# A change to a kernel

A Trainium2 kernel in Tile. Each change is traced through the code before it is run; then its result is given, and at the end why.

## The inputs

From the reference program:

~~~python
D_MODEL = 2048
BATCH = 1
SEQ = 256
DEPTH = 1
CONV_WIDTH = D_MODEL // 2
CONV_KERNEL = 31
SSM_WIDTH = D_MODEL // 2
SSM_GROUP = 16
SSM_GROUPS = SSM_WIDTH // SSM_GROUP
SSM_STATE = 64
N_BRANCHES = 2
IN_WIDTH = 2 * CONV_WIDTH + SSM_WIDTH + N_BRANCHES * D_MODEL
PEER_HEADS = 8
PEER_KEYS = 128
PEER_EXPERTS = PEER_KEYS * PEER_KEYS
PEER_QDIM = 256
PEER_HALF = PEER_QDIM // 2
PEER_TOPK = 16
PEER_TOKEN_BLOCK = 128
RMS_EPS = 1e-6
LN_EPS = 1e-5
DT_MIN = 1e-3
DT_MAX = 1e-1
DEPTH_2 = 2
CHUNK = 64
N_MIXERS = 2
EPS = 1e-6
A_HEADS = 16
A_HEAD_DIM = 128
A_INNER = A_HEADS * A_HEAD_DIM
CONV_K = 4
B_HEADS = 16
B_HEAD_DIM = 128
B_INNER = B_HEADS * B_HEAD_DIM
LEFT_CHUNKS = 8
BAND = (LEFT_CHUNKS + 1) * CHUNK
REL_CLIP = 256
_drawn_inputs = setup_inputs
def setup_inputs(seed=0):
    out = dict(first_inputs(seed))
    for name, value in second_inputs(seed + 1).items():
        if name != "x":
            out[name + "_2"] = value
    return out
def setup_inputs(seed=0):
    import zlib
    import numpy as np
    out = dict(_drawn_inputs(seed))
    spreads = {}
    factors = {'b_gate': 6.134,
     'conv_ln_b': 4.147,
     'ssm_a_re': 8.0,
     'ssm_b_re': 2.775,
     'ssm_b_im': 2.827,
     'ssm_c_re': 2.778,
     'ssm_c_im': 2.892,
     'norm_w_2': 3.129,
     'a_out_norm_w_2': 5.368,
     'b_q_norm_w_2': 8.0,
     'b_k_norm_w_2': 8.0}
    for name, (base, spread) in spreads.items():
        noise = np.random.default_rng([zlib.crc32(name.encode()), seed]).standard_normal(out[name].shape)
        drawn = base * np.exp(spread * noise) if base else spread * noise
        out[name] = __import__('jax').numpy.asarray(drawn.astype(out[name].dtype))
    for name, factor in factors.items():
        out[name] = (out[name] * factor).astype(out[name].dtype)
    return out
~~~

## The kernel

This version passes the check below. Parts that the changes do not touch are left out, as marked.

~~~python
import math
from contextlib import ExitStack
import numpy as np
import concourse.bass as bass
import concourse.tile as tile
from concourse import mybir
from concourse.masks import make_identity
F32 = mybir.dt.float32
F32R = mybir.dt.float32r
I32 = mybir.dt.int32
U32 = mybir.dt.uint32
AF = mybir.ActivationFunctionType
ALU = mybir.AluOpType
AX = mybir.AxisListType
# ... lines 15 to 21 stand in the diff
OHB = 4
GSTEP = 2
DSTEP = 4
LAG = 6
DELAY = 26
# ... lines 27 to 32 stand in the diff
MAGIC = 1.5 * 2.0**23
TWO_PI = 6.2831845
VEC = {}
_off = 0
for _n, _w in (("mix", 16), ("ffn", 16), ("fin", 16), ("na", 16), ("nb", 16), ("bgate", 32),
# ... lines 38 to 41 left out
NVEC = _off
class Side:
    def __init__(self):
        self.q = []
    def add(self, gen):
        self.q.append(gen)
    def step(self, n=1, after=None):
        if after is not None and self.q:
# ... lines 50 to 52 left out
        for _ in range(n):
            while self.q:
                try:
                    next(self.q[0])
# ... lines 57 to 61 left out
    def drain(self):
        while self.q:
            self.step()
# ... lines 65 to 67 left out
    def tile(self, shape, dt, name):
        return self.pool.tile(shape, dt, name=name, tag="e")
class K:
    def __init__(self, ctx, tc, I, O, stop=None):
        self.ctx, self.tc, self.nc, self.I, self.O = ctx, tc, tc.nc, I, O
        self.stop = stop
        nc = self.nc
        self.const = ctx.enter_context(tc.tile_pool(name="const", bufs=1))
        self.rawp = ctx.enter_context(tc.tile_pool(name="raw", bufs=3))
        self.xop = ctx.enter_context(tc.tile_pool(name="xop", bufs=1))
        self.dram = ctx.enter_context(tc.tile_pool(name="scr", bufs=1, space=DRAM))
# ... lines 79 to 81 left out
        self.vecs = c.tile([P, NVEC], F32, name="vecs")
        nc.sync.dma_start(self.vecs, I["vecs"])
        self.ident = c.tile([P, P], F32, name="ident")
        make_identity(nc, self.ident)
        self.ones = c.tile([P, P], F32, name="ones")
        nc.gpsimd.memset(self.ones, 1.0)
    def vec(self, name, i=0):
        o, w = VEC[name]
        return self.vecs[:, o + i : o + i + 1]
    def streams(self, ctx, name, width, bufs):
        tc = self.tc
# ... lines 93 to 102 stand in the diff
            wh = self.hp.tile([P, n], F32R, name="wh")
            wl = self.lp.tile([P, n], F32R, name="wl")
            with self.tc.high_priority(PRI):
                nc.scalar.copy(wh, r)
                self.mark = nc.vector.tensor_tensor(out=wl, in0=r, in1=wh.bitcast(F32), op=ALU.subtract)
            for q in range(0, n, P):
                yield wh[:, q : q + P], wl[:, q : q + P]
    def gemm(self, ps, pieces, xh, xl, between=None):
        nc = self.nc
        last = 8 * len(pieces) - 1
        k = 0
        for src in pieces:
            for wh, wl in self.load_split(src):
                nc.tensor.matmul(ps, lhsT=wh, rhs=xh[:, k, :], start=k == 0, stop=False)
                nc.tensor.matmul(ps, lhsT=wh, rhs=xl[:, k, :], start=False, stop=False)
                nc.tensor.matmul(ps, lhsT=wl, rhs=xh[:, k, :], start=False, stop=k == last)
                k += 1
                if between is not None:
                    next(between, None)
    def rsqrt(self, pool, v, shape, name, out=None):
        nc = self.nc
        si = pool.tile(shape, I32, name=name + "_si")
        nc.vector.tensor_scalar(out=si, in0=v.bitcast(I32), scalar1=1, scalar2=None, op0=ALU.logical_shift_right)
        yi = pool.tile(shape, I32, name=name + "_yi")
        nc.vector.tensor_scalar(out=yi, in0=si, scalar1=-1.0, scalar2=float(0x5F3759DF), op0=ALU.mult, op1=ALU.add)
        y = yi.bitcast(F32)
        t = si.bitcast(F32)
        for k in range(3):
            nc.vector.tensor_tensor(out=t, in0=y, in1=y, op=ALU.mult)
            nc.vector.scalar_tensor_tensor(out=t, in0=t, scalar=-0.5, in1=v, op0=ALU.mult, op1=ALU.mult)
            o = out if (out is not None and k == 2) else y
# ... lines 134 to 139 stand in the diff
        V.tensor_scalar(out=n, in0=f, scalar1=1.0 / math.log(2.0), scalar2=MAGIC, op0=ALU.mult, op1=ALU.add)
        V.tensor_scalar(out=n, in0=n, scalar1=-MAGIC, scalar2=None, op0=ALU.add)
        hi = 0.693359375
        V.scalar_tensor_tensor(out=f, in0=n, scalar=-hi, in1=f, op0=ALU.mult, op1=ALU.add)
        V.scalar_tensor_tensor(out=f, in0=n, scalar=hi - math.log(2.0), in1=f, op0=ALU.mult, op1=ALU.add)
        V.tensor_scalar(out=p, in0=f, scalar1=1.0 / 5040, scalar2=1.0 / 720, op0=ALU.mult, op1=ALU.add)
# ... lines 146 to 148 left out
        V.tensor_scalar(out=n.bitcast(I32), in0=n, scalar1=127.0, scalar2=2.0**23, op0=ALU.add, op1=ALU.mult)
        V.tensor_tensor(out=out, in0=p, in1=n, op=ALU.mult)
    def first(self):
        tc = self.tc
        with ExitStack() as ctx:
            E = ctx.enter_context
            self.big = E(tc.tile_pool(name="big", bufs=3))
            self.half = E(tc.tile_pool(name="half", bufs=2))
            with ExitStack() as c2:
                self.streams(c2, "w", *W1)
                self.gps = c2.enter_context(tc.tile_pool(name="gps", bufs=3, space=PSUM))
                with ExitStack() as c3:
                    self.ips = c3.enter_context(tc.tile_pool(name="ips", bufs=5, space=PSUM))
# ... lines 162 to 166 left out
    def operand(self):
        t = self.xop.tile([P, 8192], F32, name="X", tag="X")
        return self.pair(t, KT)
# ... lines 170 to 175 left out
    def pair(self, t, nk):
        n = nk * T
        xh = t[:, :n].bitcast(F32R).rearrange("p (k t) -> p k t", k=nk)
        xl = t[:, n : 2 * n].bitcast(F32R).rearrange("p (k t) -> p k t", k=nk)
        return xh, xl
    def mixers(self):
        nc, tc, I = self.nc, self.tc, self.I
        with ExitStack() as ctx:
# ... lines 184 to 235 stand in the diff
            nc.sync.dma_start(dw, I["conv_w"])
            nc.gpsimd.tensor_scalar(out=dw, in0=dw, scalar1=0.5, scalar2=None, op0=ALU.mult)
            nc.gpsimd.memset(glu[:, :, 0:30], 0.0)
            for j in range(8):
                pa = block(j)
                a = sm.tile([P, T], F32, name="ca")
                evict(a, pa)
                pg = block(8 + j)
                g = sm.tile([P, T], F32, name="cg")
                evict(g, pg)
                nc.scalar.activation(g, g, AF.Tanh, scale=0.5)
                nc.vector.scalar_tensor_tensor(out=glu[:, j, 30:], in0=g, scalar=1.0, in1=a, op0=ALU.add, op1=ALU.mult)
# ... lines 248 to 257 stand in the diff
            hb = c1.tile([P, 32], F32, name="hb")
            nc.gpsimd.tensor_scalar(out=hb, in0=self.vecs[:, ob : ob + 32], scalar1=0.5, scalar2=None, op0=ALU.mult)
            for j in range(32):
                ps = block(24 + j)
                g = sm.tile([P, T], F32, name="gg")
                evict(g, ps)
                nc.scalar.activation(gt[:, j, :], g, AF.Tanh, scale=0.5, bias=hb[:, j : j + 1])
# ... lines 265 to 272 stand in the diff
                nc.vector.scalar_tensor_tensor(out=gt[:, j, :], in0=gt[:, j, :], scalar=1.0, in1=ps, op0=ALU.add, op1=ALU.mult)
                side.step(STEP[4])
            side.drain()
# ... lines 276 to 280 left out
            for j in range(8):
                nc.scalar.copy(zh[:, j, :], y[:, j, :])
                nc.vector.tensor_tensor(out=zl[:, j, :], in0=y[:, j, :], in1=zh[:, j, :].bitcast(F32), op=ALU.subtract)
            bm = self.big_tile("bm")
            mh, ml = self.pair(bm, KT)
            for j in range(16):
                pv = self.gps.tile([P, 512], F32, name="g", tag="g")[:, :T]
                self.gemm(pv, [I["ssm_w_val"][j, 0]], zh, zl)
                pg = self.gps.tile([P, 512], F32, name="g", tag="g")[:, :T]
                self.gemm(pg, [I["ssm_w_gate"][j, 0]], zh, zl)
                tg = sm.tile([P, T], F32, name="tg")
                nc.scalar.activation(tg, pg, AF.Tanh, scale=0.5)
# ... lines 293 to 295 left out
                nc.vector.scalar_tensor_tensor(out=m, in0=gt[:, j, :], scalar=2.0, in1=tg, op0=ALU.mult, op1=ALU.add)
                nc.scalar.copy(mh[:, j, :], m)
                nc.vector.tensor_tensor(out=ml[:, j, :], in0=m, in1=mh[:, j, :].bitcast(F32), op=ALU.subtract)
# ... lines 299 to 304 stand in the diff
                    xr = xp.tile([P, 2, T], F32, name="xr")
                    nc.sync.dma_start(xr, I["xT"][:, j : j + 2, :])
                ps = self.gps.tile([P, 512], F32, name="g", tag="g")[:, :T]
                self.gemm(ps, [I["w_out"][j, 0], I["w_out"][j, 1]], mh, ml)
                x1 = sm.tile([P, T], F32, name="x1")
                nc.vector.scalar_tensor_tensor(out=x1, in0=ps, scalar=0.25, in1=xr[:, j % 2, :], op0=ALU.mult, op1=ALU.add)
                self.split_norm(sm, x1, self.vec("ffn", j), self.fh[:, j, :], self.fl[:, j, :], acc, j)
# ... lines 312 to 314 left out
            self.facc = acc
    def split_norm(self, sm, x, g, xh, xl, acc, j):
        self.split(x, g, xh, xl)
        self.square_sum(sm, x, acc, j)
    def split(self, x, g, xh, xl):
        nc = self.nc
        nc.scalar.activation(xh, x, AF.Copy, scale=g)
        nc.vector.scalar_tensor_tensor(out=xl, in0=x, scalar=g, in1=xh.bitcast(F32), op0=ALU.mult, op1=ALU.subtract)
    def square_sum(self, sm, x, acc, j):
        nc = self.nc
        if j == 0:
            nc.scalar.activation(acc, x, AF.Square)
        else:
            sq = sm.tile([P, T], F32, name="sq")
            nc.scalar.activation(sq, x, AF.Square)
            nc.vector.tensor_tensor(out=acc, in0=acc, in1=sq, op=ALU.add)
    def ssm_params(self, c1, cc, sp):
        nc, I = self.nc, self.I
        G = 32
        n = [0]
        def tl(w):
            a = sp[:, n[0] : n[0] + w]
            n[0] += w
            return a
        par = tl(3 * G).rearrange("p (k g) -> p k g", k=3)
        nc.sync.dma_start(par, I["ssm_par"])
        cm = tl(2 * G * 16).rearrange("p (k g h) -> p k g h", k=2, g=G)
        nc.sync.dma_start(cm, I["ssm_c"])
        are, aim, ldt = par[:, 0, :], par[:, 1, :], par[:, 2, :]
        V = nc.vector
        dt = tl(G)
        self.exp(dt, ldt, tl(G), tl(G), tl(G))
        zr = tl(G)
        V.tensor_tensor(out=zr, in0=are, in1=dt, op=ALU.mult)
        r = c1.tile([P, G], F32, name="ssm_r")
        self.exp(r, zr, tl(G), tl(G), tl(G))
        f = tl(G)
        V.tensor_tensor(out=f, in0=aim, in1=dt, op=ALU.mult)
        V.tensor_scalar(out=f, in0=f, scalar1=1.0 / (2.0 * math.pi), scalar2=None, op0=ALU.mult)
        k = tl(G)
        V.tensor_scalar(out=k, in0=f, scalar1=MAGIC, scalar2=-MAGIC, op0=ALU.add, op1=ALU.add)
        f2 = c1.tile([P, G], F32, name="ssm_f")
        V.tensor_tensor(out=f2, in0=f, in1=k, op=ALU.subtract)
# ... lines 358 to 367 stand in the diff
        V.scalar_tensor_tensor(out=ab, in0=f, scalar=-1.0, in1=f, op0=ALU.mult, op1=ALU.max)
        nc.scalar.activation(si, f, AF.Sin, scale=TWO_PI)
        nc.scalar.activation(co, ab, AF.Sin, scale=-TWO_PI, bias=self.hpi)
        nr, ni = tl(G), tl(G)
        V.tensor_tensor(out=nr, in0=r, in1=co, op=ALU.mult)
        V.tensor_scalar(out=nr, in0=nr, scalar1=-1.0, scalar2=None, op0=ALU.add)
        V.tensor_tensor(out=ni, in0=r, in1=si, op=ALU.mult)
        den, t0 = tl(G), tl(G)
        V.tensor_tensor(out=den, in0=are, in1=are, op=ALU.mult)
        V.tensor_tensor(out=t0, in0=aim, in1=aim, op=ALU.mult)
        V.tensor_tensor(out=den, in0=den, in1=t0, op=ALU.add)
        V.reciprocal(out=den, in_=den)
        kr, ki = tl(G), tl(G)
        V.tensor_tensor(out=kr, in0=nr, in1=are, op=ALU.mult)
        V.tensor_tensor(out=t0, in0=ni, in1=aim, op=ALU.mult)
        V.tensor_tensor(out=kr, in0=kr, in1=t0, op=ALU.add)
        V.tensor_tensor(out=kr, in0=kr, in1=den, op=ALU.mult)
        V.tensor_tensor(out=ki, in0=ni, in1=are, op=ALU.mult)
        V.tensor_tensor(out=t0, in0=nr, in1=aim, op=ALU.mult)
        V.tensor_tensor(out=ki, in0=ki, in1=t0, op=ALU.subtract)
        V.tensor_tensor(out=ki, in0=ki, in1=den, op=ALU.mult)
        a1 = tl(G * 16).rearrange("p (g h) -> p g h", g=G)
# ... lines 390 to 396 stand in the diff
            s = slice(64 * h, 64 * h + 64)
            d = slice(16 * h, 16 * h + 16)
            V.tensor_tensor(out=cc[s, :, 0, d], in0=a1[s], in1=a2[s], op=ALU.subtract)
            V.scalar_tensor_tensor(out=cc[s, :, 1, d], in0=a1[s], scalar=-1.0, in1=a2[s], op0=ALU.mult, op1=ALU.add)
        V.tensor_tensor(out=a1, in0=cm[:, 0], in1=kib, op=ALU.mult)
        V.tensor_tensor(out=a2, in0=cm[:, 1], in1=krb, op=ALU.mult)
        for h in range(2):
# ... lines 404 to 415 stand in the diff
            return a.rearrange("p (k t) -> p k t", k=n) if n > 1 else a
        xs = [area(wk, i, 1) for i in range(4)]
        tabs = [area(wk, 4 + 2 * i) for i in range(4)]
        t1s, t2s = (area(wk, 12), area(wb, 0)), (area(wk, 14), area(wb, 2))
        def tables(g):
            x, t = xs[g % 4], tabs[g % 4]
# ... lines 422 to 430 stand in the diff
            yield
        def scan(g):
            j, q = g // 4, g % 4
# ... lines 434 to 437 left out
            cos = t[:, 0:1, :].to_broadcast([P, 2, T])
            sin = t[:, 1:2, :].to_broadcast([P, 2, T])
            bu = self.ips.tile([P, 512], F32, name="bu", tag="i").rearrange("p (k t) -> p k t", k=2)
# ... lines 441 to 449 left out
            V.tensor_tensor(out=t1[:, 1, :], in0=t1[:, 1, :], in1=t2[:, 0, :], op=ALU.subtract)
            yield
            rb = r[:, g : g + 1].to_broadcast([P, T])
# ... lines 453 to 459 left out
        def outp(g, yp):
# ... lines 461 to 463 left out
            for n, (kind, rhs) in enumerate(((0, t1[:, 0, :]), (2, t1[:, 1, :]), (2, t2[:, 0, :]), (1, t2[:, 1, :]))):
                nc.tensor.matmul(yo, lhsT=cc[:, g, kind, :], rhs=rhs, start=n == 0, stop=n == 3, tile_position=(0, 32 * q))
        yp = None
        yield from weave([tables(0), tables(1)])
        for g in range(0, 32, 2):
            if g % 4 == 0:
                yp = self.ips.tile([P, 512], F32, name="yp", tag="i")[:, :T]
            nx = [tables(g + 2), tables(g + 3)] if g < 30 else []
            yield from weave([scan(g), scan(g + 1)] + nx)
            outp(g, yp)
            outp(g + 1, yp)
            if g % 4 == 2:
# ... lines 476 to 483 stand in the diff
                for j in js:
                    if k == 0:
                        V.tensor_scalar(out=cy[:, j, :], in0=glu[:, j, 0:T], scalar1=dw[:, j, 0:1], scalar2=self.vec("cb", j), op0=ALU.mult, op1=ALU.add)
# ... lines 487 to 508 stand in the diff
            nc.scalar.activation(cy[:, j, :], cy[:, j, :], AF.Silu, scale=self.vec("lng", j), bias=self.vec("lnb", j))
# ... lines 510 to 523 stand in the diff
    def gps_tile(self):
        return self.gps.tile([P, 512], F32, name="g", tag="g")[:, :T]
    def experts_in(self):
        nc, tc, I = self.nc, self.tc, self.I
        V = nc.vector
        with ExitStack() as ctx:
            E = ctx.enter_context
            self.ips = E(tc.tile_pool(name="ip2", bufs=1, space=PSUM))
# ... lines 532 to 543 stand in the diff
            sk = bs[:, 4096:6144].rearrange("p (k n) -> p k n", k=16)
            nc.sync.dma_start(sk, I["sub_keys"])
            side = Side()
            bt = self.big_tile("btk")
# ... lines 548 to 550 left out
            tk = self.topk(sc, bt, ijg, iota)
            def score(k, q):
                pq = self.ips.tile([P, 512], F32, name="pq", tag="i")[:, :T].rearrange("p (h n) -> p h n", h=2)
                for h in range(2):
                    nc.tensor.matmul(pq[:, h, :], lhsT=q[:, h * P : h * P + P], rhs=sk[:, k, :], start=True, stop=True)
                nc.scalar.copy(sc[:, :, k, :], pq)
                if k % 2 == 1:
                    side.add(tk(k // 2))
            q = None
            for k in range(16):
                ps = self.gps_tile()
# ... lines 562 to 567 stand in the diff
            score(15, q)
            side.add(tk(8))
            w = [self.big_tile("w0").rearrange("p (c t) -> p c t", c=32)]
            op = E(tc.tile_pool(name="oh", bufs=OHB))
            G = 0
            for c in range(P):
                gate = None
                if c > 31 and G < 32 and (c - 32) % GSTEP == 0:
                    gate = self.gates(op, wps, ijg, iota, w, G, c)
                ps = self.gps_tile()
                self.gemm(ps, [I["peer_u"][c, 0], I["peer_u"][c, 1]], xh, xl, gate)
                if gate is not None:
                    for _ in gate:
                        pass
                    G += 1
                g = sm.tile([P, T], F32, name="gg")
                V.tensor_tensor(out=g, in0=ps, in1=rstd, op=ALU.mult)
                d = self.expert(w, c)
                n = 8 * G
# ... lines 587 to 591 left out
                side.step(TSTEP, (self, self.mark))
                if c == 31:
                    side.drain()
# ... lines 595 to 599 left out
    def topk(self, sc, bt, ijg, iota):
        nc = self.nc
        V = nc.vector
        off = [0]
        def area(n):
            a = bt[:, off[0] : off[0] + n]
# ... lines 606 to 615 left out
        def head(e):
# ... lines 617 to 633 left out
            for h in range(2):
                a = top[:, h, e, 0, :].unsqueeze(2).to_broadcast([P, 16, 16])
                b = top[:, h, e, 1, :].unsqueeze(1).to_broadcast([P, 16, 16])
# ... lines 637 to 650 left out
        def last():
# ... lines 652 to 666 left out
            V.tensor_tensor(out=ex, in0=bb, in1=bb[:, :, 0:1].to_broadcast([P, 16, 16]), op=ALU.subtract)
# ... lines 668 to 671 left out
            V.tensor_tensor(out=ex, in0=ex, in1=su.unsqueeze(2).to_broadcast([P, 16, 16]), op=ALU.mult)
# ... lines 673 to 675 left out
            it = iota[:, 0:16].unsqueeze(1).unsqueeze(1).to_broadcast([P, 4, 16, 16])
            for c, sel in ((0, af), (1, bf)):
                for h in range(2):
                    s = sel[:, h * P : h * P + P].rearrange("p (e k) -> p e k", e=8)
                    for x in range(2):
                        e = slice(4 * x, 4 * x + 4)
                        V.tensor_tensor(out=eqs[x], in0=s[:, e, :].unsqueeze(3).to_broadcast([P, 4, 16, 16]), in1=it, op=ALU.is_equal)
                        yield
                    for x in range(2):
                        e = slice(4 * x, 4 * x + 4)
                        V.tensor_tensor(out=eqs[x], in0=eqs[x], in1=xf[:, h, e, c, :].unsqueeze(2).to_broadcast([P, 4, 16, 16]), op=ALU.mult)
# ... lines 687 to 691 left out
            for h in range(2):
                for k, src in enumerate((ij[:, 0, h, :], ij[:, 1, h, :], ex.rearrange("p g k -> p (g k)")[:, h * P : h * P + P])):
                    pt = self.ips.tile([P, 512], F32, name="pt", tag="i")[:, :P]
                    nc.tensor.transpose(pt, src, self.ident)
                    nc.scalar.copy(ijg[:, k, h * P : h * P + P], pt)
                yield
        return lambda e: head(e) if e < 8 else last()
    def gates(self, op, wps, ijg, iota, w, g, done):
        nc = self.nc
        V = nc.vector
        ps = wps.tile([P, 8, P], F32, name="wp", tag="w")
# ... lines 703 to 712 left out
        s = slice(8 * g, 8 * g + 8)
        for k, (a, n) in enumerate(((0, 32), (32, 32), (64, 32), (96, 16), (112, 16))):
# ... lines 715 to 718 left out
            if m < n:
                nc.scalar.copy(w[k][:, m:, s], pj[:, a + m : a + n, :])
    def experts_out(self):
        nc, tc, I = self.nc, self.tc, self.I
        V = nc.vector
        with ExitStack() as ctx:
            E = ctx.enter_context
            self.streams(ctx, "v", 512, 4)
            vps = E(tc.tile_pool(name="vps", bufs=8, space=PSUM))
            ap = E(tc.tile_pool(name="ap", bufs=2))
            xp = E(tc.tile_pool(name="xp2", bufs=1))
            sm = Tmp(E(tc.tile_pool(name="vsm", bufs=4)))
            side = Side()
            def finish(acc, j):
                x = xp.tile([P, 2, T], F32, name="x1r")
# ... lines 734 to 737 left out
            for g0, ng in ((0, 3), (3, 1)):
                acc = [vps.tile([P, 2, T], F32, name="va", tag="v") for _ in range(2 * ng)]
                for c in range(0, P, 2):
                    parts = []
                    for e in range(2):
                        a = self.expert(self.w, c + e)
                        ah = ap.tile([P, T], F32R, name=f"ah{e}")
                        nc.scalar.copy(ah, a)
                        al = ap.tile([P, T], F32R, name=f"al{e}")
                        V.tensor_tensor(out=al, in0=a, in1=ah.bitcast(F32), op=ALU.subtract)
                        parts.append((ah, al))
                    for g in range(ng):
                        for i, (wh, wl) in enumerate(self.load_split(I["peer_v"][c // 2, g0 + g])):
                            ah, al = parts[i // 4]
# ... lines 752 to 756 left out
                    side.step()
                for q in range(2 * ng):
                    side.add(finish(acc[q], 4 * g0 + 2 * q))
            side.drain()
    def take_x2(self, sm, x, j0):
        nc = self.nc
        if j0 == 0:
            self.xah, self.xal = self.operand()
            self.x2d = self.dram.tile([P, KT, T], F32, name="x2d")
        xg = [sm.tile([P, T], F32, name="xg") for _ in range(2)]
        for i in range(2):
# ... lines 768 to 770 left out
            nc.scalar.activation(xg[i], x[:, i, :], AF.Copy, scale=self.vec("fin", j))
            nc.sync.dma_start(self.x2d[:, j, :], xg[i])
            self.split(xg[i], self.vec("na", j), self.xah[:, j, :], self.xal[:, j, :])
        yield
        for i in range(2):
            self.square_sum(sm, x[:, i, :], self.acc2, j0 + i)
            self.square_sum(sm, xg[i], self.acc3, j0 + i)
        yield
    def ip(self):
        return self.ips.tile([P, 512], F32, name="ip", tag="i")
    def ip2(self):
        return self.ip()[:, :T].rearrange("p (k n) -> p k n", k=2)
    def second(self):
        tc = self.tc
        with ExitStack() as ctx:
            E = ctx.enter_context
            self.streams(ctx, "x", *W2)
            self.wide = E(tc.tile_pool(name="wide", bufs=1))
            self.keep = E(tc.tile_pool(name="keep", bufs=1))
            self.gps = E(tc.tile_pool(name="gps2", bufs=3, space=PSUM))
            self.ips = E(tc.tile_pool(name="ips2", bufs=5, space=PSUM))
            self.r1, self.rr = self.acc2, self.acc3
            with ExitStack() as c2:
                self.delta(c2)
            with ExitStack() as c2:
# ... lines 796 to 798 left out
            with ExitStack() as c2:
                self.attention(c2)
                self.attention_out(c2)
    def mean_square(self, sm, acc, name):
        nc = self.nc
        ss = self.ip()[:, :T]
        nc.tensor.matmul(ss, lhsT=self.ones, rhs=acc, start=True, stop=True)
# ... lines 806 to 808 left out
    def delta(self, ctx):
        nc, tc, I = self.nc, self.tc, self.I
        V, S = nc.vector, nc.scalar
        E = ctx.enter_context
        c = E(tc.tile_pool(name="dc", bufs=1))
        sm = Tmp(E(tc.tile_pool(name="dsm", bufs=16)))
# ... lines 815 to 817 left out
        w_in = I["a_w_in"]
        xh, xl = self.xah, self.xal
# ... lines 820 to 827 left out
        cw = c.tile([P, 48, 4], F32, name="dcw")
        nc.gpsimd.dma_start(cw, I["a_conv"])
        ss, v1 = self.mean_square(sm, self.acc2, "v1")
        r1, rr = self.r1, self.rr
        self.rsqrt(sm, v1, [P, T], "n1", out=r1)
        ss, v2 = self.mean_square(sm, self.acc3, "v2")
        t = tmp("t2", (P, T))
        V.tensor_tensor(out=t, in0=r1, in1=r1, op=ALU.mult)
        V.scalar_tensor_tensor(out=t, in0=ss, scalar=1.0 / 2048, in1=t, op0=ALU.mult, op1=ALU.mult)
        V.tensor_scalar(out=v2, in0=t, scalar1=1e-6, scalar2=None, op0=ALU.add)
        y = self.rsqrt(sm, v2, [P, T], "n2")
        V.tensor_tensor(out=rr, in0=r1, in1=y, op=ALU.mult)
# ... lines 840 to 854 left out
        V.tensor_tensor(out=x, in0=pab[0:H], in1=rr[0:H], op=ALU.mult)
        xb = tmp("xb", (P, T))[32 : 32 + H]
        V.tensor_tensor(out=xb, in0=pab[32 : 32 + H], in1=rr[32 : 32 + H], op=ALU.mult)
        V.tensor_scalar(out=x, in0=x, scalar1=self.vec("dtb")[0:H], scalar2=None, op0=ALU.add)
        S.activation(xb, xb, AF.Tanh, scale=0.5)
        V.tensor_scalar(out=gb[32 : 32 + H], in0=xb, scalar1=0.5, scalar2=0.5, op0=ALU.mult, op1=ALU.add)
# ... lines 861 to 863 left out
        V.scalar_tensor_tensor(out=e, in0=x, scalar=-1.0, in1=x, op0=ALU.mult, op1=ALU.min)
        self.exp(e, e, n, f, p)
        V.tensor_scalar(out=f, in0=e, scalar1=2.0, scalar2=None, op0=ALU.add)
        V.reciprocal(out=f, in_=f)
        V.tensor_tensor(out=e, in0=e, in1=f, op=ALU.mult)
        V.tensor_tensor(out=f, in0=e, in1=e, op=ALU.mult)
        V.tensor_scalar(out=p, in0=f, scalar1=1.0 / 15, scalar2=1.0 / 13, op0=ALU.mult, op1=ALU.add)
# ... lines 871 to 873 left out
        V.tensor_tensor(out=p, in0=p, in1=e, op=ALU.mult)
        V.tensor_scalar(out=x, in0=x, scalar1=0.0, scalar2=None, op0=ALU.max)
        V.scalar_tensor_tensor(out=x, in0=p, scalar=2.0, in1=x, op0=ALU.mult, op1=ALU.add)
        V.tensor_scalar(out=x, in0=x, scalar1=ea[:, 0:1], scalar2=-1.0, op0=ALU.mult, op1=ALU.mult)
        V.tensor_tensor_scan(out=gb[0:H], data0=msk, data1=x, initial=0.0, op0=ALU.mult, op1=ALU.add)
# ... lines 879 to 919 left out
        xs, xv, bb, tt = (tab[0:64, o : o + 256].rearrange("p (r s) -> p r s", r=16) for o in (5376, 5632, 5888, 6144))
# ... lines 921 to 925 left out
        def conv(blk, out):
            ps = self.gps_tile()
            self.gemm(ps, [w_in[blk, 0], w_in[blk, 1]], xh, xl)
            ci = cp.tile([P, 3 + T], F32, name="ci")
            nc.gpsimd.memset(ci[:, 0:3], 0.0)
            V.tensor_tensor(out=ci[:, 3:], in0=ps, in1=rr, op=ALU.mult)
            y = kv.tile([P, T], F32, name="cy")
            S.activation(y, ci[:, 0:T], AF.Copy, scale=cw[:, blk, 0:1])
            for k in range(1, 4):
                V.scalar_tensor_tensor(out=y, in0=ci[:, k : k + T], scalar=cw[:, blk, k : k + 1], in1=y, op0=ALU.mult, op1=ALU.add)
            S.activation(out, y, AF.Silu)
        def stage(h, k, v):
            q = hd[h]["q"]
            b = h % 4
            bt = bts[h // 4 % 2]
# ... lines 941 to 981 left out
        def batch(b):
            bt = bts[b % 2]
# ... lines 984 to 1023 left out
        def chain(h):
# ... lines 1025 to 1036 left out
            G = tmp("G")
# ... lines 1038 to 1047 left out
            vv = tmp("vv")
# ... lines 1049 to 1088 left out
        def finish(b):
            hs = slice(4 * b, 4 * b + 4)
            if not od:
                od.append(self.keep.tile([P, 16, T], F32, name="od", tag="o"))
# ... lines 1093 to 1108 left out
        side, heads = Side(), Side()
        for h in range(H):
# ... lines 1111 to 1117 left out
            if h % 4 == 3:
                heads.drain()
# ... lines 1120 to 1125 left out
        def split(h):
            if not pair:
                while "inverse" not in hd[12]:
                    side.step()
                xo = self.wide.tile([P, 8192], F32, name="xo", tag="W")
                pair.extend(self.pair(xo, KT))
            o = od[0][:, h, :]
            S.copy(pair[0][:, h, :], o)
            V.tensor_tensor(out=pair[1][:, h, :], in0=o, in1=pair[0][:, h, :].bitcast(F32), op=ALU.subtract)
# ... lines 1135 to 1149 left out
        side.drain()
        self.oh, self.ol = pair
    def delta_out(self, ctx):
        nc, tc, I = self.nc, self.tc, self.I
        V = nc.vector
        sm = Tmp(ctx.enter_context(tc.tile_pool(name="osm", bufs=8)))
        xp = ctx.enter_context(tc.tile_pool(name="oxp", bufs=2))
# ... lines 1157 to 1172 left out
    def attention(self, ctx):
        nc, tc, I = self.nc, self.tc, self.I
        V, S = nc.vector, nc.scalar
        E = ctx.enter_context
        c = E(tc.tile_pool(name="bc", bufs=1))
        sm = Tmp(E(tc.tile_pool(name="bsm", bufs=22)))
        bp = E(tc.tile_pool(name="bbp", bufs=6))
        sp = E(tc.tile_pool(name="bsp", bufs=4))
        hs = E(tc.tile_pool(name="bhs", bufs=5))
        w_in = I["b_w_in"]
        xh, xl = self.xbh, self.xbl
# ... lines 1184 to 1186 left out
        ss, v = self.mean_square(sm, self.acc4, "v4")
# ... lines 1188 to 1194 left out
        V.scalar_tensor_tensor(out=r2, in0=rT, scalar=1.0 / P, in1=rT, op0=ALU.mult, op1=ALU.mult)
        wqk = c.tile([P, 1], F32, name="wqk")
        V.tensor_scalar(out=wqk, in0=self.vec("bq"), scalar1=self.vec("bk"), scalar2=float(P) ** -0.5, op0=ALU.mult, op1=ALU.mult)
        att = self.att = c.tile([P, 16, T], F32, name="att")
        done = set()
        def head(h, q, k, v, bias):
            sq = hs.tile([P, 2, 2], F32, name="sq")
# ... lines 1202 to 1231 left out
            p0 = self.ip()[:, :384]
# ... lines 1233 to 1295 left out
        nc, tc, I = self.nc, self.tc, self.I
# ... lines 1297 to 1312 left out
def body(tc, I, O, stop=None):
# ... lines 1314 to 1318 left out
def lay(inputs):
# ... lines 1320 to 1353 left out
    for k, n in enumerate(("ssm_b_re", "ssm_b_im")):
        s = g[n][0].reshape(8, 4, 2, 64, 16)
        for q in range(4):
            for e in range(2):
                r0 = q * 32 + e * 16
# ... lines 1359 to 1379 left out
def kernel(**inputs):
# ... lines 1381 to 1384 left out
    I = {n: nc.dram_tensor(n, list(a.shape), mybir.dt.from_np(a.dtype), kind="ExternalInput").ap() for n, a in A.items()}
# ... lines 1386 to 1391 left out
~~~

## The check

Each version is built for the chip and then run in the instruction-level simulator with its race detector on. The run must end, and the outputs must be finite and agree with the reference within bounds. A version can fail by a data race, a semaphore race, a deadlock, NaN or inf, wrong values, a read of memory that it has not written, or a refusal by the build. The simulator fills memory that was never written with NaN and refuses most reads of bytes that still belong to an earlier tile. Tile gives a tile its slot at its first write; tiles of one tag take their slots in the order in which the code first writes them, while other ready work may be reordered; a deadlock over slots is found when the kernel is built.

## Change 1, to the kernel above

~~~diff
--- before.py
+++ after.py
@@ -15,7 +15,7 @@
 PSUM = bass.MemoryType.PSUM
 DRAM = bass.MemoryType.DRAM
 P = 128
-STEP = (9, 3, 3, 2, 3)
+STEP = (9, 3, 3, 4, 3)
 W1 = (1024, 2)
 W2 = (512, 4)
 PRI = None
@@ -27,6 +27,8 @@
 ZSTEP = 5
 BSTEP = 1
 NQ = 3
+CDVE = ((0, 1, 2), (3, 4))
+CPE = (5, 6, 7)
 TSTEP = 2
 T = 256
 KT = 16
@@ -93,10 +95,13 @@
         self.width = width
         self.hp = ctx.enter_context(tc.tile_pool(name=name + "h", bufs=bufs))
         self.lp = ctx.enter_context(tc.tile_pool(name=name + "l", bufs=bufs))
+    def fetch(self, src):
+        raw = self.rawp.tile([P, 1024], F32, name="raw")
+        self.nc.sync.dma_start(raw, src)
+        return raw
     def load_split(self, src):
         nc = self.nc
-        raw = self.rawp.tile([P, 1024], F32, name="raw")
-        nc.sync.dma_start(raw, src)
+        raw = src if src.space != DRAM else self.fetch(src)
         n = self.width
         for o in range(0, 1024, n):
             r = raw[:, o : o + n]
@@ -134,6 +139,28 @@
             nc.vector.scalar_tensor_tensor(out=o, in0=t, scalar=1.5, in1=y, op0=ALU.add, op1=ALU.mult)
             y = o
         return y
+    def token_sums(self, parts):
+        ps = self.ips.tile([P, 512], F32, name="ts", tag="i")[:, :T].rearrange("p (a n) -> p a n", a=2)
+        start = True
+        for x, stop in parts:
+            for a in range(2):
+                self.nc.tensor.matmul(ps[:, a, :], lhsT=x[:, a * P : a * P + P], rhs=self.ones, start=start, stop=stop and a == 1)
+                start = False
+        return ps
+    def token_rsqrt(self, pool, ps, scale, eps, name, out=None):
+        v = pool.tile([P, 2], F32, name=name + "_v")
+        self.nc.vector.tensor_scalar(out=v, in0=ps[:, :, 0], scalar1=scale, scalar2=eps, op0=ALU.mult, op1=ALU.add)
+        return self.rsqrt(pool, v, [P, 2], name, out=out)
+    def spread(self, pool, col, out):
+        nc = self.nc
+        dg = pool.tile([P, 2, P], F32, name="dg2")
+        for a in range(2):
+            nc.scalar.activation(dg[:, a, :], self.ident, AF.Copy, scale=col[:, a : a + 1])
+        ps = self.ips.tile([P, 512], F32, name="sp", tag="i")[:, :T]
+        nc.tensor.matmul(ps, lhsT=self.ones, rhs=dg.rearrange("p a n -> p (a n)"), start=True, stop=True)
+        if out is not None:
+            nc.scalar.copy(out, ps)
+        return ps
     def exp(self, out, x, n, f, p):
         V = self.nc.vector
         V.tensor_scalar(out=f, in0=x, scalar1=-87.0, scalar2=88.0, op0=ALU.max, op1=ALU.min)
@@ -184,52 +211,52 @@
             E = ctx.enter_context
             c1 = E(tc.tile_pool(name="c1", bufs=1))
             sm = Tmp(E(tc.tile_pool(name="sm", bufs=8)))
-            xp = E(tc.tile_pool(name="xp", bufs=2))
             w_in = I["w_in"]
             tc.keep_in_program_order(nc.scalar.preload_act_table_set("silu_and_others"))
             xh, xl = self.operand()
             bt = self.big_tile("bt")
             x0 = bt[:, :4096].rearrange("p (k t) -> p k t", k=KT)
-            xg = bt[:, 4096:].rearrange("p (k t) -> p k t", k=KT)
-            ss = self.ips.tile([P, 512], F32, name="ss", tag="i")[:, :T]
             o, w = VEC["mix"]
-            for q in range(4):
-                s = slice(4 * q, 4 * q + 4)
-                nc.sync.dma_start(x0[:, s, :], I["xT"][:, s, :])
-            for q in range(4):
-                s = slice(4 * q, 4 * q + 4)
-                g = self.vecs[:, o + 4 * q : o + 4 * q + 4].unsqueeze(2).to_broadcast([P, 4, T])
-                nc.vector.tensor_tensor(out=xg[:, s, :], in0=x0[:, s, :], in1=g, op=ALU.mult)
-                nc.scalar.copy(xh[:, s, :], xg[:, s, :])
-                nc.vector.tensor_tensor(out=xl[:, s, :], in0=xg[:, s, :], in1=xh[:, s, :].bitcast(F32), op=ALU.subtract)
-            for q in range(4):
-                s = slice(4 * q, 4 * q + 4)
-                nc.scalar.activation(x0[:, s, :], x0[:, s, :], AF.Square)
-                for k in range(4 * q, 4 * q + 4):
-                    nc.tensor.matmul(ss, lhsT=self.ones, rhs=x0[:, k, :], start=k == 0, stop=k == KT - 1)
-            vv = sm.tile([P, T], F32, name="vv")
-            nc.vector.tensor_scalar(out=vv, in0=ss, scalar1=1.0 / 2048, scalar2=1e-6, op0=ALU.mult, op1=ALU.add)
+            first = []
+            for q in range(8):
+                nc.sync.dma_start(x0[:, 2 * q : 2 * q + 2, :], I["xT"][:, 2 * q : 2 * q + 2, :])
+                if q in (0, 3):
+                    first.append(self.fetch(w_in[16, len(first)]))
+            def split_x():
+                for k in range(KT):
+                    self.split(x0[:, k, :], self.vec("mix", k), xh[:, k, :], xl[:, k, :])
+                    yield
             rstd = c1.tile([P, T], F32, name="rstd")
-            self.rsqrt(sm, vv, [P, T], "r0", out=rstd)
             sp = self.big_tile("sp")
             sw = self.big_tile("sw")
             u = sw[:, 0:2048].rearrange("p (k t) -> p k t", k=8)
             y = sw[:, 2048:4096].rearrange("p (k t) -> p k t", k=8)
             cc = sw[:, 4096:7168].rearrange("p (g k c) -> p g k c", g=32, k=3)
-            prm = self.ssm_params(c1, cc, sp)
             def evict(dst, ps):
                 nc.vector.tensor_tensor(out=dst, in0=ps, in1=rstd, op=ALU.mult)
             def block(n):
                 ps = self.gps.tile([P, 512], F32, name="g", tag="g")[:, :T]
                 self.gemm(ps, [w_in[n, 0], w_in[n, 1]], xh, xl)
                 return ps
-            for j in range(8):
+            xs = split_x()
+            next(xs), next(xs)
+            p0 = self.gps_tile()
+            self.gemm(p0, first, xh, xl, xs)
+            for q in range(8):
+                nc.scalar.activation(x0[:, 2 * q : 2 * q + 2, :], x0[:, 2 * q : 2 * q + 2, :], AF.Square)
+            p1 = block(17)
+            ss = self.token_sums((x0[:, k, :], k == KT - 1) for k in range(KT))
+            self.spread(sm, self.token_rsqrt(sm, ss, 1.0 / 2048, 1e-6, "r0"), rstd)
+            evict(u[:, 0, :], p0)
+            evict(u[:, 1, :], p1)
+            prm = self.ssm_params(c1, cc, sp)
+            for j in range(2, 8):
                 ps = block(16 + j)
                 evict(u[:, j, :], ps)
             cw = self.big_tile("cw")
             wk = self.half_tile("wk")
             side = Side()
-            side.add(self.ssm_scan(c1, prm, u, y, cc, wk, (sw[:, 7168:8192], cw[:, 4864:5888]), cw[:, 5888:6912]))
+            side.add(self.ssm_scan(c1, prm, u, y, cc, wk, (sw[:, 7168:8192], cw[:, 4864:5888]), cw[:, 5888:7168]))
             glu = cw[:, 0:2288].rearrange("p (k t) -> p k t", k=8)
             cy = cw[:, 2304:4352].rearrange("p (k t) -> p k t", k=8)
             dw = cw[:, 4352:4600].rearrange("p (k t) -> p k t", k=8)
@@ -248,10 +275,12 @@
                 side.step(STEP[0])
             ch, cl = self.pair(self.half_tile("cp"), 8)
             side2 = Side()
-            side2.add(self.conv(sm, glu, cy, dw, ch, cl, ((0, 1), (2, 3), (4, 5))))
-            dg = E(tc.tile_pool(name="dg", bufs=3))
+            side2.add(self.conv(glu, cy, dw, CDVE))
+            c4 = E(ExitStack())
+            dg = c4.enter_context(tc.tile_pool(name="dg", bufs=3))
             side3 = Side()
-            side3.add(self.conv_pe(dg, glu, cy, dw, (6, 7)))
+            side3.add(self.conv_pe(c1, dg, glu, cy, dw, CPE))
+            norm = self.conv_norm(sm, cy, ch, cl)
             bg = self.big_tile("bg")
             gt = bg.rearrange("p (k t) -> p k t", k=32)
             ob, _ = VEC["bgate"]
@@ -265,8 +294,11 @@
                 side.step(STEP[1])
                 side2.step(STEP[2])
                 side3.step(STEP[3])
-            side3.drain()
+                if not side3.q and norm is not None:
+                    side2.add(norm)
+                    norm = None
             side2.drain()
+            c4.close()
             for j in range(16):
                 ps = self.gps.tile([P, 512], F32, name="g", tag="g")[:, :T]
                 self.gemm(ps, [I["conv_w_out"][j, 0]], ch, cl)
@@ -299,6 +331,7 @@
             self.fh, self.fl = self.operand()
             self.x1d = self.dram.tile([P, KT, T], F32, name="x1d")
             acc = self.acc2
+            xp = E(tc.tile_pool(name="xp", bufs=2))
             xr = None
             for j in range(16):
                 if j % 2 == 0:
@@ -358,10 +391,6 @@
         f = f2
         self.magic = c1.tile([P, 1], F32, name="magic")
         nc.gpsimd.memset(self.magic, MAGIC)
-        fh = c1.tile([P, G], F32, name="ssm_fh")
-        V.tensor_scalar(out=fh, in0=f, scalar1=1.5 * 2.0**8, scalar2=-1.5 * 2.0**8, op0=ALU.add, op1=ALU.add)
-        fl = c1.tile([P, G], F32, name="ssm_fl")
-        V.tensor_tensor(out=fl, in0=f, in1=fh, op=ALU.subtract)
         self.hpi = c1.tile([P, 1], F32, name="hpi")
         nc.gpsimd.memset(self.hpi, math.pi / 2)
         si, co, ab = tl(G), tl(G), tl(G)
@@ -390,7 +419,7 @@
         a2 = tl(G * 16).rearrange("p (g h) -> p g h", g=G)
         krb = kr.unsqueeze(2).to_broadcast([P, G, 16])
         kib = ki.unsqueeze(2).to_broadcast([P, G, 16])
-        V.memset(cc, 0.0)
+        nc.gpsimd.memset(cc, 0.0)
         V.tensor_tensor(out=a1, in0=cm[:, 0], in1=krb, op=ALU.mult)
         V.tensor_tensor(out=a2, in0=cm[:, 1], in1=kib, op=ALU.mult)
         for h in range(2):
@@ -404,12 +433,12 @@
             s = slice(64 * h, 64 * h + 64)
             d = slice(16 * h, 16 * h + 16)
             V.scalar_tensor_tensor(out=cc[s, :, 2, d], in0=a1[s], scalar=-1.0, in1=a2[s], op0=ALU.mult, op1=ALU.subtract)
-        return r, f2, fh, fl
+        return r, f2
     def ssm_scan(self, c1, prm, u, y, cc, wk, bms, wb):
         nc, I = self.nc, self.I
         V = nc.vector
-        r, f, fh, fl = prm
-        it = c1.tile([P, T], F32, name="it")
+        r, f = prm
+        it = wb[:, 1024:1280]
         nc.gpsimd.iota(it, pattern=[[1, T]], base=0, channel_multiplier=0, allow_small_or_imprecise_dtypes=True)
         def area(w, i, n=2):
             a = w[:, 256 * i : 256 * (i + n)]
@@ -422,9 +451,8 @@
             nc.scalar.activation(t[:, 0, :], it, AF.Identity, scale=f[:, g : g + 1], bias=self.magic)
             nc.scalar.activation(t[:, 0, :], t[:, 0, :], AF.Identity, scale=-1.0, bias=self.magic)
             yield
-            V.scalar_tensor_tensor(out=x, in0=it, scalar=fh[:, g : g + 1], in1=t[:, 0, :], op0=ALU.mult, op1=ALU.add)
-            yield
-            V.scalar_tensor_tensor(out=x, in0=it, scalar=fl[:, g : g + 1], in1=x, op0=ALU.mult, op1=ALU.add)
+            V.scalar_tensor_tensor(out=x, in0=it, scalar=f[:, g : g + 1], in1=t[:, 0, :], op0=ALU.mult, op1=ALU.add)
+            yield
             nc.scalar.activation(t[:, 1, :], x, AF.Sin, scale=TWO_PI)
             nc.scalar.activation(x, x, AF.Abs)
             self.last_sin = nc.scalar.activation(t[:, 0, :], x, AF.Sin, scale=-TWO_PI, bias=self.hpi)
@@ -476,8 +504,8 @@
                 j = g // 4
                 V.scalar_tensor_tensor(out=y[:, j, :], in0=u[:, j, :], scalar=self.vec("ssmd", j), in1=yp, op0=ALU.mult, op1=ALU.add)
             yield
-    def conv(self, sm, glu, cy, dw, ch, cl, dve):
-        nc, tc, I = self.nc, self.tc, self.I
+    def conv(self, glu, cy, dw, dve):
+        nc = self.nc
         V = nc.vector
         for js in dve:
             for k in range(31):
@@ -487,22 +515,23 @@
                     else:
                         V.scalar_tensor_tensor(out=cy[:, j, :], in0=glu[:, j, k : k + T], scalar=dw[:, j, k : k + 1], in1=cy[:, j, :], op0=ALU.mult, op1=ALU.add)
                 yield
+    def conv_norm(self, sm, cy, ch, cl):
+        nc = self.nc
+        V = nc.vector
         mu = self.ips.tile([P, 512], F32, name="mu", tag="i")[:, :T]
         for j in range(8):
             nc.tensor.matmul(mu, lhsT=self.ones, rhs=cy[:, j, :], start=j == 0, stop=j == 7)
         ms = sm.tile([P, T], F32, name="ms")
         nc.scalar.activation(ms, mu, AF.Copy, scale=1.0 / 1024)
         yield
-        va = self.ips.tile([P, 512], F32, name="va", tag="i")[:, :T]
-        for j in range(8):
-            V.tensor_tensor(out=cy[:, j, :], in0=cy[:, j, :], in1=ms, op=ALU.subtract)
-            sq = sm.tile([P, T], F32, name="sq")
-            nc.scalar.activation(sq, cy[:, j, :], AF.Square)
-            nc.tensor.matmul(va, lhsT=self.ones, rhs=sq, start=j == 0, stop=j == 7)
-        yield
-        vs = sm.tile([P, T], F32, name="vs")
-        V.tensor_scalar(out=vs, in0=va, scalar1=1.0 / 1024, scalar2=1e-5, op0=ALU.mult, op1=ALU.add)
-        rs = self.rsqrt(sm, vs, [P, T], "ln")
+        def squares():
+            for j in range(8):
+                V.tensor_tensor(out=cy[:, j, :], in0=cy[:, j, :], in1=ms, op=ALU.subtract)
+                sq = sm.tile([P, T], F32, name="sq")
+                nc.scalar.activation(sq, cy[:, j, :], AF.Square)
+                yield sq, j == 7
+        va = self.token_sums(squares())
+        rs = self.spread(sm, self.token_rsqrt(sm, va, 1.0 / 1024, 1e-5, "ln"), None)
         yield
         for j in range(8):
             V.tensor_tensor(out=cy[:, j, :], in0=cy[:, j, :], in1=rs, op=ALU.mult)
@@ -510,14 +539,28 @@
             nc.scalar.copy(ch[:, j, :], cy[:, j, :])
             V.tensor_tensor(out=cl[:, j, :], in0=cy[:, j, :], in1=ch[:, j, :].bitcast(F32), op=ALU.subtract)
         yield
-    def conv_pe(self, dg, glu, cy, dw, js):
+    def conv_pe(self, c1, dg, glu, cy, dw, js):
         nc = self.nc
+        n = js[0]
+        dh = c1.tile([P, len(js), 31], F32R, name="dwh")
+        nc.scalar.copy(dh, dw[:, n:, :])
+        dl = c1.tile([P, len(js), 31], F32, name="dwl")
+        nc.vector.tensor_tensor(out=dl, in0=dw[:, n:, :], in1=dh.bitcast(F32), op=ALU.subtract)
         for j in js:
+            gh = dg.tile([P, 30 + T], F32R, name="gh", bufs=1)
+            nc.scalar.copy(gh, glu[:, j, :])
+            gl = dg.tile([P, 30 + T], F32R, name="gl", bufs=1)
+            nc.vector.tensor_tensor(out=gl, in0=glu[:, j, :], in1=gh.bitcast(F32), op=ALU.subtract)
+            yield
             ps = self.ips.tile([P, 512], F32, name="cps", tag="i")[:, :T]
             for k in range(31):
-                d = dg.tile([P, P], F32, name="diag")
-                nc.scalar.activation(d, self.ident, AF.Copy, scale=dw[:, j, k : k + 1])
-                nc.tensor.matmul(ps, lhsT=d, rhs=glu[:, j, k : k + T], start=k == 0, stop=k == 30)
+                d = [dg.tile([P, P], F32R, name="d%d" % i) for i in range(2)]
+                nc.scalar.activation(d[0], self.ident, AF.Copy, scale=dh.bitcast(F32)[:, j - n, k : k + 1])
+                nc.scalar.activation(d[1], self.ident, AF.Copy, scale=dl[:, j - n, k : k + 1])
+                h, l = gh[:, k : k + T], gl[:, k : k + T]
+                nc.tensor.matmul(ps, lhsT=d[0], rhs=h, start=k == 0, stop=False)
+                nc.tensor.matmul(ps, lhsT=d[0], rhs=l, start=False, stop=False)
+                nc.tensor.matmul(ps, lhsT=d[1], rhs=h, start=False, stop=k == 30)
                 if k == 30:
                     nc.scalar.activation(cy[:, j, :], ps, AF.Identity, bias=self.vec("cb", j))
                 yield
@@ -532,12 +575,7 @@
             wps = E(tc.tile_pool(name="wps", bufs=2, space=PSUM))
             c2 = E(tc.tile_pool(name="c2", bufs=1))
             sm = Tmp(E(tc.tile_pool(name="sm2", bufs=4)))
-            ss = self.ips.tile([P, 512], F32, name="ss", tag="i")[:, :T]
-            nc.tensor.matmul(ss, lhsT=self.ones, rhs=self.facc, start=True, stop=True)
-            vv = sm.tile([P, T], F32, name="vv")
-            V.tensor_scalar(out=vv, in0=ss, scalar1=1.0 / 2048, scalar2=1e-6, op0=ALU.mult, op1=ALU.add)
             rstd = c2.tile([P, T], F32, name="rstd2")
-            self.rsqrt(sm, vv, [P, T], "r1", out=rstd)
             xh, xl = self.fh, self.fl
             bs = self.big_tile("bs")
             sc = bs[:, 0:4096].rearrange("p (h k n) -> p h k n", h=2, k=16)
@@ -562,6 +600,9 @@
                 self.gemm(ps, [I["peer_w_q"][k, 0], I["peer_w_q"][k, 1]], xh, xl)
                 if q is not None:
                     score(k - 1, q)
+                else:
+                    ss = self.token_sums([(self.facc, True)])
+                    self.spread(sm, self.token_rsqrt(sm, ss, 1.0 / 2048, 1e-6, "r1"), rstd)
                 q = sm.tile([P, T], F32, name="q")
                 V.tensor_tensor(out=q, in0=ps, in1=rstd, op=ALU.mult)
                 side.step(TSTEP, (self, self.mark))
~~~

### Trace

1. The diff, hunk by hunk.
 - `STEP[3]` goes from 2 to 4. `CDVE`/`CPE` split the eight conv blocks 5/3.
 - `fetch` is split from `load_split`; pool `raw`, 3 slots.
 - `token_sums`, `token_rsqrt` and `spread` are new: `ips` tag "i" (one bank each) and `Tmp` tag "e".
 - `mixers` start: `xg` is gone, splits go straight from `x0`, blocks 16 and 17 run before `rstd`, and `wb` grows to `cw[:, 5888:7168]`.
 - Conv set-up: `c4` holds `dg`, and `norm` is a separate generator queued when `side3` empties.
 - `xp` is opened later.
 - `ssm_params` drops `fh`/`fl`, and the `cc` memset moves to GpSimd. `ssm_scan` places `it` in `wb` and forms `x` in one step.
 - `conv_norm` uses the new helpers; `conv_pe` uses F32R pairs.
 - `experts_in` computes `rstd2` inside the `k` loop.

2. `fetch` and the first gemm. `first` takes `w_in[16, 0]` at q=0 and `w_in[16, 1]` at q=3, so two of three raw slots are held. `raw = src if src.space != DRAM else self.fetch(src)` passes an SBUF tile through, and `w_in[17, 0]` takes the third slot. The next piece waits for `first[0]`, whose reads end in p0's gemm, earlier in the code. That a tile and an input AP both carry `.space` is not printed. No slot cycle arises.

3. Are the operands split before each matmul? `next(xs), next(xs)` emits splits 0 and 1. After matmul k, `next(between, None)` emits split k+2: after k=0 split 2, after k=7 split 9, after k=13 split 15. At k=14 the generator ends, and the default absorbs it. So `xh[:, k, :]` is always written before the matmul at k. The in-place `AF.Square` on `x0` is emitted after all sixteen splits and follows their reads through Tile's tracking.

4. `token_sums` in PSUM. For x=0, a=0, `start=True` clears the bank's bits and writes columns 0–127. For a=1, `start=False` meets clear bits on columns 128–255. The Trainium skill's PSUM page says a matmul without `first_mm` overwrites where the bit is clear, so nothing stale is added. At x=1 both halves have set bits and add. The final matmul is a=1 with `stop=True`; half a=0 never gets its own stop. The same page says `last_mm` has no observable effect, and the group is one bank. The read `ps[:, :, 0]` comes after all 32 matmuls.

5. Values. `lhsT` is [128 features, 128 tokens] and `rhs` is ones, so row n of half a is the sum for token 128a+n. The statistic is [P, 2]. With `out=None`, `rsqrt` returns the `yi` view. `spread` makes two diagonals, and `ones.T @ diag` puts `col[n, a]` in column 128a+n of every partition. This is the layout `evict` expects in `rstd`.

6. Slots at the start. `p0` and `p1` hold two of three "g" banks until `rstd`; the third is free for j=2. `ts` and `sp` use "i". `ss`, the rsqrt and the spread do not depend on evicts of `p0`, so no cycle forms. For the big tiles, `bt` is written first, then `sw` (through `u`), then `sp`: three slots. `cw` takes the first freed slot, and `bt` is last read in `token_sums`. That closes.

7. Memory of `cw`. `area(wb, 0)` covers 0–511, `area(wb, 2)` covers 512–1023, and `it = wb[:, 1024:1280]` is `cw` 6912–7167. `glu` ends at 2288, `cy` at 4352, `dw` at 4600 and `bms[1]` at 5888. There is no overlap, and `iota` writes `it` before `tables(0)`.

8. Does one product replace `fh`/`fl` safely? ACT forms MAGIC plus `it*f`, giving the nearest integer k. VectorE then rounds `it*f` and subtracts k. A half-integer below 128 is exact in fp32, and rounding is monotone, so a product at or below k+0.5 cannot round past it. Hence |x| ≤ 0.5, and 0.5·6.2831845 stays below pi. The product error is at most about 2^-18 cycle, some 2.4e-5 rad, the size that the rounding of `f` times 255 already brings. The number of yields in `tables` is unchanged.

9. Conv pacing. `conv` has 62 yields at 3 per block and ends in block 21. `conv_pe` yields 3·(1+31)=96 at 4 per block: 24 blocks, and the 25th finds the end. `if not side3.q and norm is not None` then queues `norm` behind `conv`. Thus `mu` reads `cy[:, 0..7]` only after all writers are emitted. With 32 blocks, `norm` is certainly queued, and `side2.drain()` finishes it before `ch` is read.

10. `conv_pe` operands. `dw[:, 5:, :]` is [P, 3, 31], matching `dh`, and `j - n` runs 0, 1, 2. `gh` is 30+256=286 wide, and the last slice is 30:286. Both matmul operands are F32R, and the three products omit only low times low. `d[1]` is `dl` rounded to F32R, a second-order error. Offset `k` is element-aligned. `gh`/`gl` have one slot: the copy for j=6 waits on matmul 30 of j=5, whose diagonals precede it on ScalarE. That closes.

11. "i" banks under interleaving. The scan holds `yp` and two `bu`, and `conv_pe` holds one `cps`: four of five. During `norm`, `cps` is gone and `mu` is released after `ms`. `ts` ends at the `v` read, before `sp`, and `sp` is held over a yield as `rs`. Peak is four. The multiply by `rs` has one PSUM input, so the second-PSUM-input hazard does not apply.

12. Pools. `dg` grows by about 3.8 KiB to 3·2·512+2·1144, `dwh`/`dwl` add 744 bytes, and `it`, `fh`, `fl` give back 1280. `xp`, 4096 bytes, opens only after `c4.close()`. No growth results. `dg` is the last pool opened when it closes.

13. `experts_in`. `ip2` has one bank: `ts`, then `sp`, then `pq`, each released by a read emitted before the next write. `sm2` has four slots: `v`, `si`, `yi`, `dg2`, exactly four. `q` takes one already released. `rstd` is written at k=0 before the first `q` product, and `facc` is [P, T].

14. The `cc` memset on GpSimd targets SBUF, and Tile orders the later VectorE writes after it.

15. Weighing. Every suspicion closes on printed lines. The riskiest new access is the shared-bank sum in `token_sums`, closed by `start = False` after a single clearing matmul. Residual doubt rests on `.space` and the per-tile `bufs=1` argument. The forecast is that the version passes.

Verdict before the run: it passes the check (chance of passing: 86 in 100).

### Result

The version passed the check.

## Why change 1 passed

A near version read memory that it had not written, or went out of bounds:

~~~text
RuntimeError: Attempt to read data for sbuf tensor cw_787 (id: 72) accessed memory that's potentially conflicting with
  - bt_103 (line 198, 
~~~

From that version to this one:

~~~diff
--- before.py
+++ after.py
@@ -16,5 +16,5 @@
 DRAM = bass.MemoryType.DRAM
 P = 128
-STEP = (9, 3, 3, 2, 3)
+STEP = (9, 3, 3, 4, 3)
 W1 = (1024, 2)
 W2 = (512, 4)
@@ -276,9 +276,10 @@
             ch, cl = self.pair(self.half_tile("cp"), 8)
             side2 = Side()
-            side2.add(self.conv(sm, glu, cy, dw, ch, cl, CDVE))
+            side2.add(self.conv(glu, cy, dw, CDVE))
             c4 = E(ExitStack())
             dg = c4.enter_context(tc.tile_pool(name="dg", bufs=3))
             side3 = Side()
             side3.add(self.conv_pe(c1, dg, glu, cy, dw, CPE))
+            norm = self.conv_norm(sm, cy, ch, cl)
             bg = self.big_tile("bg")
             gt = bg.rearrange("p (k t) -> p k t", k=32)
@@ -294,5 +295,7 @@
                 side2.step(STEP[2])
                 side3.step(STEP[3])
-            side3.drain()
+                if not side3.q and norm is not None:
+                    side2.add(norm)
+                    norm = None
             side2.drain()
             c4.close()
@@ -502,6 +505,6 @@
                 V.scalar_tensor_tensor(out=y[:, j, :], in0=u[:, j, :], scalar=self.vec("ssmd", j), in1=yp, op0=ALU.mult, op1=ALU.add)
             yield
-    def conv(self, sm, glu, cy, dw, ch, cl, dve):
-        nc, tc, I = self.nc, self.tc, self.I
+    def conv(self, glu, cy, dw, dve):
+        nc = self.nc
         V = nc.vector
         for js in dve:
@@ -513,4 +516,7 @@
                         V.scalar_tensor_tensor(out=cy[:, j, :], in0=glu[:, j, k : k + T], scalar=dw[:, j, k : k + 1], in1=cy[:, j, :], op0=ALU.mult, op1=ALU.add)
                 yield
+    def conv_norm(self, sm, cy, ch, cl):
+        nc = self.nc
+        V = nc.vector
         mu = self.ips.tile([P, 512], F32, name="mu", tag="i")[:, :T]
         for j in range(8):
~~~

The place most easily broken is the hand-over of `cy`. `conv` fills blocks 0–4, `conv_pe` fills 5–7, and the `mu` matmuls read all eight. The rule comes from the code: a generator's read follows only those writes that were emitted before it. The line that keeps this right is `if not side3.q and norm is not None:`, helped by a `STEP[3]` of 4.

In the near version the norm was the tail of `conv`. Its 62 yields at 3 per block ran out in the 21st block, so the `mu` matmuls were emitted there. By then `side3` had made 20·2 = 40 steps. Each block of `conv_pe` takes 32, so only `cy[:, 5, :]` was written, and blocks 6 and 7 were not. The bytes of block 6 still held the earlier `bt` tile. The message says just that: a read of `cw_787`, which contains `cy`, conflicting with `bt_103`. It does not name the reading instruction, so the `mu` matmul is the likely one.

Here 96 yields at 4 per block end in the 24th block, the 25th finds the queue empty, and only then is `norm` added. At 3 per block the 96 steps would use up all 32 blocks, `side3.q` would not empty and `norm` would never be queued (not run).

On a chip. No chip run of this version is shown, and a pass in the simulator leaves that open.

The trace in hindsight. The forecast was right, and step 9 decided it: conv ends in block 21, `conv_pe` takes 24 blocks, and `norm` is queued in the 25th. All three recount correctly. Step 15 instead ranked `token_sums` as the riskiest access; the near version's message points to the `cy` hand-over.

One rough figure: step 12's "`dg` grows by about 3.8 KiB". Before padding, 5360 − 1536 = 3824 bytes, or 3.73 KiB. Its conclusion stands, since 3824 + 744 − 1280 = 3288 is less than the 4096 of `xp`.

The pass settles the doubts left in steps 2 and 15 about `.space` and the per-tile `bufs=1` argument. Step 9 relied on the partly left-out body of `Side.step`, and step 7 on the unseen size of a big tile.

To carry over. When one interleaved generator reads what another in a different queue writes, count both sides' steps up to the read; or queue the reader only after the writer's queue is empty, and check that enough steps remain for it to empty.
